# A change to a kernel

A Trainium2 kernel in Tile for eight cores. Each change is traced through the code before it is run; then its result is given, and at the end why.

## The inputs

From the reference program:

~~~python
D_MODEL = 2048
BATCH = 1
SEQ = 512
DEPTH = 1
GRID_W = 64
ROPE_THETA = 10000.0
RMS_EPS = 1e-6
Q_BLOCK = 128
N_HEADS_A = 8
N_KV_A = 2
HEAD_DIM_A = 128
GROUPS_A = N_HEADS_A // N_KV_A
N_HEADS_B = 8
Q_LORA = 512
KV_LORA = 512
NOPE_DIM_B = 128
ROPE_DIM_B = 64
V_DIM_B = 128
QK_DIM_B = NOPE_DIM_B + ROPE_DIM_B
D_FF = ((8 * D_MODEL // 3 + 255) // 256) * 256
PLE_DIM = 256
COL_SIZES = (
    N_HEADS_A * HEAD_DIM_A,
    N_KV_A * HEAD_DIM_A,
    N_KV_A * HEAD_DIM_A,
    Q_LORA,
    KV_LORA,
    ROPE_DIM_B,
    D_MODEL,
    D_MODEL,
)
IN_COLS = sum(COL_SIZES)
SPLITS = tuple(int(s) for s in np.cumsum(COL_SIZES)[:-1])
kernel_name = "hybrid_gqa_mla_gated_encoder_block"
_drawn_inputs = setup_float32
def setup_float32(seed: int = 0) -> dict:
    key = jax.random.key(0)
    ks = jax.random.split(key, 32)
    f32 = jnp.float32
    def w(k, shape, fan_in):
        return jax.random.normal(k, shape, f32) * (fan_in ** -0.5)
    def gain(k, n):
        return 1.0 + 0.02 * jax.random.normal(k, (DEPTH, n), f32)
    return {
        "x": jax.random.normal(ks[0], (BATCH, SEQ, D_MODEL), f32),
        "p": jax.random.normal(ks[1], (DEPTH, BATCH, SEQ, PLE_DIM), f32),
        "g_mix": gain(ks[2], D_MODEL),
        "w_in": w(ks[3], (DEPTH, D_MODEL, IN_COLS), D_MODEL),
        "q_norm_a": gain(ks[4], HEAD_DIM_A),
        "k_norm_a": gain(ks[5], HEAD_DIM_A),
        "q_a_norm": gain(ks[6], Q_LORA),
        "w_q_b": w(ks[7], (DEPTH, Q_LORA, N_HEADS_B * QK_DIM_B), Q_LORA),
        "kv_a_norm": gain(ks[8], KV_LORA),
        "w_kv_b": w(ks[9], (DEPTH, KV_LORA, N_HEADS_B * (NOPE_DIM_B + V_DIM_B)), KV_LORA),
        "w_a_out": w(ks[10], (DEPTH, N_HEADS_A * HEAD_DIM_A, D_MODEL), N_HEADS_A * HEAD_DIM_A),
        "w_b_out": w(ks[11], (DEPTH, N_HEADS_B * V_DIM_B, D_MODEL), N_HEADS_B * V_DIM_B),
        "w_o": w(ks[12], (DEPTH, D_MODEL, D_MODEL), D_MODEL),
        "g_ffn": gain(ks[13], D_MODEL),
        "w_gate_up": w(ks[14], (DEPTH, D_MODEL, 2 * D_FF), D_MODEL),
        "w_down": w(ks[15], (DEPTH, D_FF, D_MODEL), D_FF),
        "g_ple": gain(ks[16], D_MODEL),
        "w_ple_gate": w(ks[17], (DEPTH, D_MODEL, D_MODEL), D_MODEL),
        "w_ple_proj": w(ks[18], (DEPTH, PLE_DIM, D_MODEL), PLE_DIM),
        "g_ple_post": gain(ks[19], D_MODEL),
        "g_final": 1.0 + 0.02 * jax.random.normal(ks[20], (D_MODEL,), f32),
    }
def setup_float32(seed=0):
    import zlib
    import numpy as np
    out = dict(_drawn_inputs(seed))
    spreads = {}
    factors = {'g_mix': 8.0,
     'q_norm_a': 8.0,
     'k_norm_a': 8.0,
     'q_a_norm': 8.0,
     'kv_a_norm': 8.0,
     'g_ffn': 4.1,
     'g_ple': 64.0,
     'g_ple_post': 55.248,
     'g_final': 8.263}
    for name, (base, spread) in spreads.items():
        noise = np.random.default_rng([zlib.crc32(name.encode()), seed]).standard_normal(out[name].shape)
        drawn = base * np.exp(spread * noise) if base else spread * noise
        out[name] = __import__('jax').numpy.asarray(drawn.astype(out[name].dtype))
    for name, factor in factors.items():
        out[name] = (out[name] * factor).astype(out[name].dtype)
    return out
def setup_inputs():
    return {k: jnp.asarray(v).astype(jnp.bfloat16) for k, v in setup_float32(0).items()}
~~~

## The kernel

This version passes the check below.

~~~python
import numpy as np
import concourse.bass as bass
from concourse import mybir
from concourse.libnrt import PhysicalAddress, get_dma_mask_from_physical, logical_to_physical_core_id
F32 = mybir.dt.float32
BF = mybir.dt.bfloat16
F16 = mybir.dt.float16
FR = mybir.dt.float32r
ALU = mybir.AluOpType
ACT = mybir.ActivationFunctionType
AX = mybir.AxisListType
EPS = 1e-6
ALL = ("core_a", "core_b", "hbm")
def input_shard_spec():
    return {
        "w_q_b": (None, None, ALL),
        "w_kv_b": (None, None, ALL),
        "w_a_out": (None, None, ALL),
        "w_b_out": (None, None, ALL),
        "w_o": (None, None, ALL),
        "w_down": (None, None, ALL),
        "w_ple_gate": (None, None, ALL),
        "w_ple_proj": (None, None, ALL),
        "g_ffn": (None, ALL),
        "g_ple": (None, ALL),
        "g_ple_post": (None, ALL),
        "g_final": (ALL,),
    }
def rope_tables():
    row = np.repeat(np.arange(8, dtype=np.float32), 64)
    col = np.tile(np.arange(64, dtype=np.float32), 8)
    def cs(d):
        half = d // 2
        inv = (1.0 / (np.float32(10000.0) ** (np.arange(0, half, 2, dtype=np.float32) / half))).astype(np.float32)
        a = np.stack([row[:, None] * inv[None], col[:, None] * inv[None]], 1).astype(np.float32)
        return np.cos(a), np.sin(a)
    ca, sa = cs(128)
    cb, sn = cs(64)
    cbf = np.stack([cb, cb], 2).reshape(512, 64)
    sbf = np.stack([-sn, sn], 2).reshape(512, 64)
    t = np.concatenate([ca.reshape(512, 64), sa.reshape(512, 64), cbf, sbf], 1).astype(np.float32)
    return t.reshape(4, 128, 256).transpose(1, 0, 2).reshape(128, 1024).copy()
def kernel(tc, ins, outs):
    nc = tc.nc
    out = outs[0]
    G8 = [list(range(8))]
    V, A, T, P, SY = nc.vector, nc.scalar, nc.tensor, nc.gpsimd, nc.sync
    pid = nc.partition_id()
    rope_d = nc.inline_tensor(rope_tables(), name="rope_c")
    ET = mybir.EngineType
    sync_dep = lambda a, b, why: tc.add_manual_dep(
        a.ins, b.ins.name, mybir.DependencyInfo(mybir.DependencyClass.Sync, mybir.DependencyReason.DATA), reason=why
    )
    with (
        tc.sbuf_pool(name="main", bufs=1) as mp,
        tc.psum_pool(name="ps", bufs=8) as pp,
        tc.manual_schedule(engines={ET.PE, ET.Activation, ET.DVE, ET.Pool, ET.SP}),
    ):
        cnt = [0]
        wpool = [None]
        def sb(shape, dt, name, pool=None):
            return (pool or mp).tile(shape, dt, name=name)
        def wk(shape, dt, tag):
            cnt[0] += 1
            return wpool[0].tile(shape, dt, name=f"{tag}{cnt[0]}", tag=tag)
        def bank(shape, dt=F32):
            cnt[0] += 1
            return pp.tile(shape, dt, name=f"ps{cnt[0]}", tag="b")
        chain = []
        def load(dst, src, after=None, depth=2):
            i = SY.dma_start(dst, src)
            if len(chain) >= depth:
                sync_dep(i, chain[-depth], "load throttle")
            if after is not None:
                sync_dep(i, after, "load after exchange")
            chain.append(i)
            return i
        s1cm = tc.sbuf_pool(name="s1", bufs=1, side="right")
        s1 = s1cm.__enter__()
        w1cm = tc.sbuf_pool(name="w1", bufs=2, side="right")
        w1 = w1cm.__enter__()
        wpool[0] = w1
        s0cm = tc.sbuf_pool(name="s0", bufs=1)
        s0 = s0cm.__enter__()
        big = sb([128, 6 * 4096], F16, "big")
        off = [0]
        def carve(shape, dt):
            n = int(np.prod(shape[1:])) * mybir.dt.size(dt) // 2
            ap = big[:, off[0] : off[0] + n]
            off[0] += n
            assert off[0] <= 6 * 4096
            if dt != F16:
                ap = ap.bitcast(dt)
            return ap if len(shape) == 2 else ap.rearrange("p (a b) -> p a b", a=shape[1])
        wz = sb([128, 512], BF, "wz", s0)
        V.memset(wz[:], 0.0)
        actw = sb([128, 1], F32, "actw")
        xs = sb([128, 1024], BF, "xs", s0)
        xq = pid // 2
        xh = pid % 2
        identf = sb([128, 128], F32, "identf")
        grow = sb([16, 128], BF, "grow", s0)
        growl = sb([8, 128], BF, "growl", s0)
        rope = carve([128, 4, 256], F32)
        SY.dma_start(rope, rope_d[:, :].rearrange("p (t c) -> p t c", t=4))
        SY.dma_start(xs[:], ins["x"][0, bass.ds(xq * 128, 128), bass.ds(xh * 1024, 1024)])
        A.dma_start(grow[:], ins["g_mix"][0].rearrange("(a p) -> a p", p=128))
        A.dma_start(growl[0:4, :], ins["q_a_norm"][0].rearrange("(a p) -> a p", p=128))
        A.dma_start(growl[4:8, :], ins["kv_a_norm"][0].rearrange("(a p) -> a p", p=128))
        onesf = sb([128, 128], F32, "onesf")
        V.memset(onesf[:], 1.0)
        P.affine_select(identf[:], onesf[:], [[-1, 128]], ALU.is_equal, 0.0, base=0, channel_multiplier=1)
        A.activation(actw[:], wz[:, 0:1], ACT.Exp)
        gqk = sb([128, 2, 128], BF, "gqk", s1)
        warm = bank([128, 512])
        for _ in range(10):
            T.matmul(warm[:], wz[:, 0:128], wz[:], start=True, stop=True)
        win = ins["w_in"][0].rearrange("(k p) c -> p k c", p=128)
        wtq = sb([128, 16, 128], BF, "wtq", s0)
        wtk = sb([128, 16, 72], BF, "wtk", s0)
        wl = sb([128, 16, 128], BF, "wl", s0)
        wg = carve([128, 16, 512], BF)
        wgA = wg.rearrange("p (h k) c -> p h k c", h=2)
        winA = win.rearrange("p (h k) c -> p h k c", h=2)
        def load_wgA(q):
            return [(wgA[:, h, q * 4 : q * 4 + 4, 0:256], winA[:, h, q * 4 : q * 4 + 4, bass.ds(pid * 256 + 2624, 256)]) for h in range(2)]
        for d, src in load_wgA(0):
            SY.dma_start(d, src)
        wlA = wl[:].rearrange("p (h k) c -> p h k c", h=2)
        def load_wl(q):
            return [(wlA[:, h, q * 4 : q * 4 + 4, :], winA[:, h, q * 4 : q * 4 + 4, bass.ds(pid * 128 + 1536, 128)]) for h in range(2)]
        for d, src in load_wl(0):
            chain.append(SY.dma_start(d, src))
        xTp = [carve([128, 8, 256], F16) for _ in range(4)]
        xo = sb([128, 4, 256], BF, "xo")
        wq = sb([128, 4, 192], BF, "wq", s1)
        wkv = sb([128, 4, 256], BF, "wkv", s1)
        mhalf = sb([128, 16], F32, "mhalf")
        P.memset(mhalf[:], -0.5)
        grows = sb([128, 4, 256], BF, "grows")
        ringA = [sb([128, 4096], F16, f"ringA{h}") for h in range(2)]
        ringB = [sb([128, 4224], F16, "ringB0"), sb([128, 4608], F16, "ringB1")]
        rA = [ringA[q // 2][:, (q % 2) * 2048 : (q % 2) * 2048 + 2048].rearrange("p (s c) -> p s c", s=8) for q in range(4)]
        rB = [ringB[q // 2][:, (q % 2) * 2048 : (q % 2) * 2048 + 2048].rearrange("p (s c) -> p s c", s=8) for q in range(4)]
        lg = ringB[0][:].rearrange("p (s c) -> p s c", s=8)
        tmg = ringB[1][:].bitcast(F32).rearrange("p (s c) -> p s c", s=8)
        sst_shape = lambda i, q: (8, 2 if i == 2 else 1)
        sst = [[sb([128, *sst_shape(i, q)], F32, f"sst{i}{q}") for q in range(4)] for i in range(3)]
        sse_g = sb([128, 8, 4], F32, "sse_g")
        ssk_g = sb([128, 8, 4], F32, "ssk_g")
        actg = [[big[:, (h * 3 + g) * 4096 : (h * 3 + g + 1) * 4096].rearrange("p (s c) -> p s c", s=8) for g in range(3)] for h in range(2)]
        for q in range(4):
            V.memset(sst[2][q][:], 0.0)
        cc1 = tc.collective(
            replica_groups=G8,
            shared_outs=[sse_g[:], ringA[0][:], ringA[1][:], ringB[0][:], ringB[1][:]]
            + [a[:] for b in sst for a in b]
            + [ssk_g[:]]
            + [big[:, 6 * 4096 - 2 : 6 * 4096]],
            sems=48,
        )
        cc = cc1.__enter__()
        sems = list(cc.sems)
        def bcast(dst, src):
            s = sems.pop(0)
            if src.dtype == F16:
                dst, src = dst.bitcast(mybir.dt.uint16), src.bitcast(mybir.dt.uint16)
            inc = cc.remote_dma_broadcast_einops(dst, src, remote_sem=s, repeat="R p f -> S p R f")
            cc.wait_inc(s, inc, acquire=[dst])
        def send0(*pairs):
            s = sems.pop(0)
            for arm in tc.SwitchCoreId([ET.Pool], n=256):
                r = arm.logical % 8
                phys = [logical_to_physical_core_id(arm.logical - r + i, arm.node_id_4, trn_type="TRN2") for i in range(8)]
                masks = [get_dma_mask_from_physical(p, phys[0]) for p in phys]
                to = PhysicalAddress.from_phys(phys[0], node_id=arm.node_id_4)
                for dst, src in pairs:
                    cc.remote_dma(dst[:, r, :], src, remote_sem=s, pid=to.pnc, routing_id=to.rid, dma_engine_mask=masks[r])
                if r == 0:
                    cc.wait_inc(s, len(pairs) * sum(m.bit_count() for m in masks), acquire=[dst for dst, _ in pairs])
        onesr = sb([128, 128], FR, "onesr")
        V.tensor_copy(onesr[:], onesf[:])
        onesb = sb([128, 1], BF, "onesb")
        V.memset(onesb[:], 1.0)
        identb = sb([128, 128], BF, "identb")
        V.tensor_copy(identb[:], identf[:])
        ident = sb([128, 128], F16, "ident")
        V.tensor_copy(ident[:], identf[:])
        dg = sb([128, 4, 128], FR, "diag")
        def rstd(dst, ss, n, cols):
            P.tensor_scalar(dst, ss, 1.0 / n, EPS, op0=ALU.mult, op1=ALU.add)
            P.tensor_tensor(dst, dst, mhalf[:, 0:cols], op=ALU.pow)
        def row_diag(rcols, n):
            for t in range(n):
                V.tensor_scalar(dg[:, t, :], identf[:], rcols[:, t : t + 1], None, op0=ALU.mult)
        def row_bcast(dst, n):
            ps = bank([128, 512])
            T.matmul(ps[:, 0 : n * 128], onesr[:], dg[:, 0:n, :].rearrange("p t c -> p (t c)"), start=True, stop=True)
            A.copy(dst, ps[:, 0 : n * 128])
        gcol = sb([128, 24], F32, "gcol")
        glat = sb([128, 1], F32, "glat")
        gps = bank([128, 1024], BF)
        T.transpose(gps[:, 0:16], grow[:], identb[0:16, 0:16])
        V.tensor_copy(gcol[:, 0:16], gps[:, 0:16])
        ssx = sb([128, 4], F32, "ssx")
        tmq = sb([128, 4, 128], F32, "tmq", s1)
        tmo = sb([128, 4, 72], F32, "tmo", s1)
        sqa = sb([128, 256], F32, "sqa", s0)
        lps = bank([128, 512])
        gps01 = [bank([128, 512]) for _ in range(2)]
        gx = sb([128, 8], F32, "gx", s0)
        V.tensor_copy(gx[:], gcol[:, bass.ds(xh * 8, 8)])
        xsT = sb([128, 4, 256], F16, "xsT", s0)
        for j in range(4):
            ps = bank([128, 1024], BF)
            for i in range(2):
                T.transpose(ps[:, i * 128 : (i + 1) * 128], xs[:, (2 * j + i) * 128 : (2 * j + i + 1) * 128], identb[:])
            if j % 2 == 0:
                V.tensor_tensor(
                    xsT[:, j, :].rearrange("p (k c) -> p k c", k=2),
                    ps[:, 0:256].rearrange("p (k c) -> p k c", k=2),
                    gx[:, 2 * j : 2 * j + 2].unsqueeze(2).broadcast_to([128, 2, 128]),
                    op=ALU.mult,
                )
            else:
                for i in range(2):
                    ev = A.activation(xsT[:, j, i * 128 : (i + 1) * 128], ps[:, i * 128 : (i + 1) * 128], ACT.Copy, scale=gx[:, 2 * j + i : 2 * j + i + 1])
            bcast(xTp[j], xsT[:, j, :])
        for _ in range(12):
            T.matmul(warm[:], wz[:, 0:128], wz[:], start=True, stop=True)
        for d, src in load_wl(1):
            load(d, src, after=ev, depth=4)
        load(xo[:], ins["x"][0, :, bass.ds(pid * 256, 256)].rearrange("(t p) c -> p t c", p=128), depth=4)
        for i, n in enumerate(("q_norm_a", "k_norm_a")):
            SY.dma_start(gqk[:, i, :], ins[n][0:1, :].broadcast_to([128, 128]))
        load(wtk[:, :, 0:64], win[:, :, bass.ds(pid * 64 + 1024, 64)], depth=4)
        load(wtk[:, :, 64:72], win[:, :, bass.ds(pid * 8 + 2560, 8)], depth=4)
        for d, src in load_wgA(1):
            load(d, src, depth=4)
        wtqA = wtq[:].rearrange("p (h k) c -> p h k c", h=2)
        for h in range(2):
            load(wtqA[:, h], winA[:, h, :, bass.ds(pid * 128, 128)], depth=5)
        xTv = [x.rearrange("p (t h) (i c) -> p t h i c", t=4, i=2) for x in xTp]
        def xrhs(k):
            return xTv[(k % 8) // 2][:, :, k // 8, k % 2, :]
        def xtile(k, t):
            return xTv[(k % 8) // 2][:, t, k // 8, k % 2, :]
        ks = [h * 8 + 2 * j + i for j in range(4) for h in range(2) for i in range(2)]
        def lat_mm(p):
            for k in ks[p * 4 : p * 4 + 4]:
                T.matmul(lps[:], wl[:, k, :], xrhs(k), start=(k == ks[0]), stop=(k == ks[-1]))
        def gate_mm(ps, g, k0, n):
            for k in ks[k0 : k0 + n]:
                T.matmul(ps[:], wg[:, k, g * 128 : (g + 1) * 128], xrhs(k), start=(k == ks[0]), stop=(k == ks[-1]))
        lout = sb([128, 528], F16, "lout", s1)
        sqz = sb([128, 512], BF, "sqz", s1)
        for p in range(4):
            if p < 2:
                gate_mm(gps01[0], 0, p * 4, 4)
                gate_mm(gps01[1], 1, p * 4, 4)
            lat_mm(p)
            if p == 0:
                T.transpose(gps[:, 16:24], growl[:], identb[0:8, 0:8])
                V.tensor_copy(gcol[:, 16:24], gps[:, 16:24])
                V.tensor_copy(glat[:], gcol[:, bass.ds(pid + 16, 1)])
        for t in range(4):
            V.tensor_tensor_reduce(
                out=sqa[:], in0=xo[:, t, :], in1=xo[:, t, :], scale=1.0, scalar=0.0, op0=ALU.mult, op1=ALU.add,
                accum_out=lout[:, 520 + 2 * t : 522 + 2 * t].bitcast(F32),
            )
        A.activation(lout[:, 0:512], lps[:], ACT.Copy, scale=glat[:])
        A.activation(sqz[:], lps[:], ACT.Square)
        def gate_chunks(g, n=4):
            ps = [gps01[g] if g < 2 else None]
            def mk(k0):
                def f():
                    if k0 == 0:
                        ps[0] = bank([128, 512])
                    gate_mm(ps[0], g, k0, n)
                return f
            def ev():
                z = wk([128, 512], F16, "gz")
                V.tensor_tensor(z[:], ps[0][:], RX[:], op=ALU.mult)
                A.activation(sig[:, g, :], z[:], ACT.Tanh, scale=0.5)
            return [mk(k0) for k0 in range(0, 16, n)], ev
        g0, g0e = gate_chunks(0)
        g1, g1e = gate_chunks(1, 2)
        g2, g2e = gate_chunks(2, 2)
        g3, g3e = gate_chunks(3, 2)
        def tm_group(dst, w, copy):
            ps = bank([128, 512])
            n = dst.shape[2]
            for t in range(4):
                for k in range(16):
                    T.matmul(ps[:, t * n : t * n + n], xtile(k, t), w[:, k, :], start=(k == 0), stop=(k == 15))
            copy(dst, ps[:, 0 : 4 * n].rearrange("p (t c) -> p t c", t=4))
        gn = sb([128, 2, 128], BF, "gn", s1)
        rpA = rope[:, :, 0:64].rearrange("p t (h d) -> p t h d", h=2)
        rpAs = rope[:, :, 64:128].rearrange("p t (h d) -> p t h d", h=2)
        ctB = rope[:, :, 128:192]
        stB = rope[:, :, 192:256]
        v5 = lambda a: a.rearrange("p t (h x d) -> p t h x d", h=2, x=2)
        ctA = [carve([128, 4, 128], F32) for _ in range(2)]
        stA = [carve([128, 4, 128], F32) for _ in range(2)]
        def tables_a(i, xs_=(0, 1)):
            for x in xs_:
                for h in range(2):
                    o = h * 64 + x * 32
                    oo = h * 64 + (1 - x) * 32
                    V.tensor_tensor(ctA[i][:, :, o : o + 32], rpA[:, :, h, :], gqk[:, i, o : o + 32].unsqueeze(1).broadcast_to([128, 4, 32]), op=ALU.mult)
                    gsrc = gn if x == 0 else gqk
                    V.tensor_tensor(stA[i][:, :, o : o + 32], rpAs[:, :, h, :], gsrc[:, i, oo : oo + 32].unsqueeze(1).broadcast_to([128, 4, 32]), op=ALU.mult)
        rx = sb([128, 4], F32, "rx")
        rx2 = sb([128, 4], F32, "rx2")
        ssp = bank([128, 512])
        for t in range(4):
            T.matmul(ssp[:, t : t + 1], sqz[:, t * 128 : (t + 1) * 128], onesb[:], start=True, stop=True)
        ev = V.tensor_copy(lout[:, 512:520].bitcast(F32), ssp[:, 0:4])
        bcast(lg, lout[:])
        load(wq[:], ins["w_q_b"][0].rearrange("(k p) c -> p k c", p=128), after=ev, depth=5)
        tm_group(tmo[:], wtk, A.copy)
        for f in g0[2:]:
            f()
        ssko = sb([128, 4], F32, "ssko")
        ssjk = sb([128, 64], F32, "ssjk", s1)
        bcast(tmg, tmo[:].rearrange("p t c -> p (t c)"))
        sent = cc.last_trigger
        for t in range(4):
            ev = A.activation(ssjk[:], tmo[:, t, 0:64], ACT.Square, accum_out=ssko[:, t : t + 1])
            if t == 0:
                load(wkv[:], ins["w_kv_b"][0].rearrange("(k p) c -> p k c", p=128), after=ev, depth=4)
        bcast(ssk_g[:], ssko[:])
        V.tensor_scalar(gn[:], gqk[:], -1.0, None, op0=ALU.mult)
        tables_a(1)
        tables_a(0)
        psq = bank([128, 512])
        for h in range(2):
            for t in range(4):
                for k in range(h * 8, h * 8 + 8):
                    T.matmul(psq[:, t * 128 : t * 128 + 128], xtile(k, t), wtq[:, k, :], start=(k == 0 and t == 0), stop=(k == 15 and t == 3))
        A.copy(tmq[:], psq[:].rearrange("p (t c) -> p t c", t=4))
        ssl = sb([128, 2, 4], F32, "ssl")
        ssv = lg[:, :, 512:520].bitcast(F32).rearrange("p (a s) t -> p a t s", a=2)
        rl = sb([128, 2, 4], F32, "rl")
        sB = sb([128, 4], F32, "sB")
        nsB = sb([128, 4], F32, "nsB")
        rl8 = rl[:].rearrange("p a t -> p (a t)")
        rxi = []
        def rx_chain():
            rxi.append(V.tensor_reduce(ssx[:], lg[:, :, 520:528].bitcast(F32).rearrange("p s t -> p t s"), axis=AX.X, op=ALU.add))
            V.tensor_reduce(ssl[:], ssv, axis=AX.X, op=ALU.add)
            rstd(rx[:], ssx[:], 2048, 4)
            P.tensor_tensor(rx2[:], rx[:], rx[:], op=ALU.mult)
            row_diag(rx, 4)
        def rl_chain():
            P.tensor_tensor(rl[:], ssl[:], rx2[:].unsqueeze(1).broadcast_to([128, 2, 4]), op=ALU.mult)
            rstd(rl8, rl8, 512, 8)
            P.tensor_tensor(rl[:], rl[:], rx[:].unsqueeze(1).broadcast_to([128, 2, 4]), op=ALU.mult)
            P.tensor_scalar(sB[:], rl[:, 0, :], 192.0**-0.5, None, op0=ALU.mult)
            P.tensor_scalar(nsB[:], rl[:, 0, :], -(192.0**-0.5), None, op0=ALU.mult)
        s0cm.__exit__(None, None, None)
        wgucm = tc.sbuf_pool(name="wgup", bufs=1)
        wgup = wgucm.__enter__()
        m1cm = tc.sbuf_pool(name="m1", bufs=1, reuse_waits="tile")
        m1 = m1cm.__enter__()
        wmcm = tc.sbuf_pool(name="wm", bufs=2, reuse_waits="tile")
        wm = wmcm.__enter__()
        wgu = [sb([128, 2, 16, 256], BF, f"wgu{i}", wgup) for i in range(2)]
        wpp = sb([128, 2, 256], BF, "wpp", m1)
        wa = sb([128, 8, 256], BF, "wa", m1)
        wb = sb([128, 8, 256], BF, "wb", m1)
        wo = sb([128, 16, 256], BF, "wo", m1)
        sig = sb([128, 4, 512], F16, "sig", m1)
        pin = sb([128, 4, 256], BF, "pin", s1)
        rx_chain()
        for q in range(2):
            for h in range(2):
                load(wgA[:, h, q * 4 : q * 4 + 4, 256:512], winA[:, h, q * 4 : q * 4 + 4, bass.ds(pid * 256 + 4672, 256)], after=rxi[0], depth=6)
        load(pin[:], ins["p"][0, 0].rearrange("(t p) c -> p t c", p=128), depth=4)
        load(wpp[:], ins["w_ple_proj"][0].rearrange("(k p) c -> p k c", p=128), depth=4)
        for i, n in enumerate(("g_ffn", "g_ple", "g_ple_post")):
            SY.dma_start(grows[:, i, :], ins[n][0:1, :].broadcast_to([128, 256]))
        SY.dma_start(grows[:, 3, :], ins["g_final"].rearrange("(o c) -> o c", o=1).broadcast_to([128, 256]))
        load(wa[:], ins["w_a_out"][0].rearrange("(k p) c -> p k c", p=128), depth=4)
        load(wb[:], ins["w_b_out"][0].rearrange("(k p) c -> p k c", p=128), depth=4)
        wov = ins["w_o"][0].rearrange("(k p) c -> p k c", p=128)
        for q in range(2):
            load(wo[:, q * 8 : q * 8 + 8, :], wov[:, q * 8 : q * 8 + 8, :], depth=4)
        wguv = ins["w_gate_up"][0].rearrange("(k p) c -> p k c", p=128)
        def load_gu(j, i, depth, after=None, qs=(0, 1)):
            for q in qs:
                load(wgu[j][:, i, q * 8 : q * 8 + 8, :], wguv[:, q * 8 : q * 8 + 8, bass.ds(pid * 704 + (i * 5632 + j * 256), 256)], depth=depth, after=after)
        load_gu(0, 0, 4)
        load_gu(0, 1, 4)
        load_gu(1, 0, 2)
        RX = sb([128, 512], F32, "RX", s1)
        def do_rope(E, dst, src, ct, st, t1, t2):
            E.tensor_tensor(t1, src, ct, op=ALU.mult)
            for x in range(2):
                E.tensor_tensor(v5(t2)[:, :, :, x, :], v5(src)[:, :, :, 1 - x, :], v5(st)[:, :, :, x, :], op=ALU.mult)
            E.tensor_tensor(dst, t1, t2, op=ALU.add)
        def transpose4(dst, src, d):
            ps = bank([128, 1024], F16)
            for t in range(4):
                T.transpose(ps[0:d, t * 128 : (t + 1) * 128], src[:, t, :], ident[:])
            A.copy(dst, ps[0:d, 0:512])
        def scale_chain(dst, ss, n):
            P.tensor_tensor(dst, ss, rx2[:], op=ALU.mult)
            rstd(dst, dst, n, 4)
            P.tensor_tensor(dst, dst, rx[:], op=ALU.mult)
        rp1 = carve([128, 4, 128], F32)
        rp2 = carve([128, 4, 128], F32)
        qr = sb([128, 4, 128], F16, "qr", s1)
        ssq = sb([128, 4], F32, "ssq")
        junk = sb([128, 128], F32, "junk", s1)
        for t in range(4):
            A.activation(junk[:], tmq[:, t, :], ACT.Square, accum_out=ssq[:, t : t + 1])
        sA = sb([128, 4], F32, "sA")
        nsA = sb([128, 4], F32, "nsA")
        rl_chain()
        do_rope(V, qr[:], tmq[:], ctA[0], stA[0], rp1, rp2)
        qTA = sb([128, 512], F16, "qTA", s1)
        kTA = sb([128, 512], F16, "kTA", s1)
        kpT = sb([64, 512], F16, "kpT", s1)
        qnT = sb([128, 512], F16, "qnT", s1)
        qpe = sb([128, 4, 64], F32, "qpe", s1)
        qpr = sb([128, 4, 64], F16, "qpr", s1)
        qpT = sb([64, 512], F16, "qpT", s1)
        kvB = sb([128, 4, 256], F16, "kvB", s1)
        knB = kvB[:, :, 0:128]
        vB = kvB[:, :, 128:256]
        knT = sb([128, 512], F16, "knT", s1)
        pr1 = sb([128, 4, 64], F32, "pr1", s1)
        pr2 = sb([128, 4, 64], F32, "pr2", s1)
        ps = bank([128, 4, 128])
        for t in range(4):
            for k in range(4):
                T.matmul(ps[:, t, 0:64], lg[:, k, t * 128 : (t + 1) * 128], wq[:, k, 128:192], start=(k == 0), stop=(k == 3))
        psq = ps
        ps = bank([128, 512])
        for k in range(4):
            T.matmul(ps[:], wq[:, k, 0:128], lg[:, k, 0:512], start=(k == 0), stop=(k == 3))
        A.copy(qnT[:], ps[:])
        for f in g1[4:7]:
            f()
        transpose4(qTA[:], qr, 128)
        tg = tmg.rearrange("p s (t c) -> p s t c", t=4)
        g4 = pid // 4
        kA = sb([128, 4, 128], F32, "kA", s1)
        kvps = {}
        def kv_proj(t2):
            ps = bank([128, 2, 256])
            for t in range(2):
                tt = t2 * 2 + t
                for k in range(4):
                    T.matmul(ps[:, t, :], lg[:, 4 + k, tt * 128 : (tt + 1) * 128], wkv[:, k, :], start=(k == 0), stop=(k == 3))
            kvps[t2] = ps
        def kv_ev(t2):
            ps = kvps[t2]
            for t in range(2):
                tt = t2 * 2 + t
                A.activation(kvB[:, tt, :], ps[:, t, :], ACT.Copy, scale=rl[:, 1, tt : tt + 1])
        kv_proj(0)
        kv_ev(0)
        g1[7]()
        kv_proj(1)
        ssk = sb([128, 4], F32, "ssk")
        rk = sb([128, 4], F32, "rk")
        V.tensor_copy(kA[:].rearrange("p t (s c) -> p t s c", s=2), tg[:, bass.ds(g4 * 2, 2), :, 0:64].rearrange("p s t c -> p t s c"))
        V.tensor_reduce(ssk[:], ssk_g[:, bass.ds(g4 * 2, 2), :].rearrange("p s t -> p t s"), axis=AX.X, op=ALU.add)
        scale_chain(rk[:], ssk[:], 128)
        scale_chain(sA[:], ssq[:], 128)
        P.tensor_scalar(nsA[:], sA[:], -(128.0**-0.5), None, op0=ALU.mult)
        P.tensor_scalar(sA[:], sA[:], 128.0**-0.5, None, op0=ALU.mult)
        kr = sb([128, 4, 128], F16, "kr", s1)
        krr = sb([128, 4, 64], F32, "krr", s1)
        kpr = sb([128, 4, 64], F16, "kpr", s1)
        vA = sb([128, 4, 128], F16, "vA", s1)
        do_rope(V, kA[:], kA[:], ctA[1], stA[1], rp1, rp2)
        V.tensor_tensor(kr[:], kA[:], rk[:].unsqueeze(2).broadcast_to([128, 4, 128]), op=ALU.mult)
        V.tensor_copy(qpe[:], psq[:, :, 0:64])
        do_rope(P, qpr[:], qpe[:], ctB, stB, pr1[:], pr2[:])
        P.tensor_copy(krr[:].rearrange("p t (s c) -> p t s c", s=8), tg[:, :, :, 64:72].rearrange("p s t c -> p t s c"))
        do_rope(P, krr[:], krr[:], ctB, stB, pr1[:], pr2[:])
        P.tensor_tensor(kpr[:], krr[:], rx[:].unsqueeze(2).broadcast_to([128, 4, 64]), op=ALU.mult)
        transpose4(kTA[:], kr, 128)
        kv_ev(1)
        oout = [sb([128, 2, 128], F16, f"oout{q}", m1) for q in range(4)]
        units = [(0, 0), (0, 1), (0, 2), (0, 3), (1, 0), (1, 1), (1, 2), (1, 3)]
        st = [dict() for _ in units]
        pes = [sb([128, 512], F16, f"pe{i}", s1) for i in range(4)]
        ums = sb([128, 8], F32, "ums")
        unb = sb([128, 8], F32, "unb")
        urs = sb([128, 8], F32, "urs")
        def u_score(i):
            hd, qt = units[i]
            q0 = qt * 128
            ps = st[i]["ps"] = bank([128, 512])
            if hd == 0:
                T.matmul(ps[:], qTA[:, q0 : q0 + 128], kTA[:], start=True, stop=True)
            else:
                T.matmul(ps[:], qnT[:, q0 : q0 + 128], knT[:], start=True, stop=False)
                T.matmul(ps[:], qpT[:, q0 : q0 + 128], kpT[:], start=False, stop=True)
        def u_exp(i):
            hd, qt = units[i]
            s_, ns_ = (sA, nsA) if hd == 0 else (sB, nsB)
            ps, c = st[i]["ps"], slice(i, i + 1)
            V.reduce_max(ums[:, c], ps[:], axis=AX.X)
            V.tensor_tensor(unb[:, c], ums[:, c], ns_[:, qt : qt + 1], op=ALU.mult)
            A.activation(pes[i % 4][:], ps[:], ACT.Exp, bias=unb[:, c], scale=s_[:, qt : qt + 1], accum_out=urs[:, c])
        def u_dq(i):
            rc = wk([128, 1], F32, "rc")
            V.reciprocal(rc[:], urs[:, i : i + 1])
            dq = st[i]["dq"] = wk([128, 128], F16, "dq")
            V.tensor_scalar(dq[:], ident[:], rc[:], None, op0=ALU.mult)
        def u_transpose(i):
            dq = st[i]["dq"]
            ps = st[i]["pt_ps"] = bank([128, 4, 128])
            for k in range(4):
                T.matmul(ps[:, k, :], pes[i % 4][:, k * 128 : (k + 1) * 128], dq[:], start=True, stop=True)
        def u_ptcopy(i):
            pt = st[i]["pt"] = wk([128, 4, 128], F16, "pt")
            (V.tensor_copy if i in (1, 2, 7) else A.copy)(pt[:], st[i]["pt_ps"][:])
        def u_pv(i):
            hd, qt = units[i]
            po = bank([128, 512])
            v = vA if hd == 0 else vB
            for k in range(4):
                T.matmul(po[:, 0:128], v[:, k, :], st[i]["pt"][:, k, :], start=(k == 0), stop=(k == 3))
            A.copy(oout[qt][:, hd, :], po[:, 0:128])
            if hd == 1:
                bcast(rA[qt], oout[qt][:].rearrange("p h c -> p (h c)"))
        pT = sb([128, 2, 512], BF, "pT", s1)
        eg = sb([128, 4, 256], F32, "eg")
        esq = sb([128, 256], BF, "esq", s1)
        sse = sb([128, 4], F32, "sse")
        eps_ = []
        def e_transpose():
            for c in range(2):
                ps = bank([128, 1024], BF)
                for t in range(4):
                    T.transpose(ps[:, t * 128 : (t + 1) * 128], pin[:, t, c * 128 : (c + 1) * 128], identb[:])
                eps_.append(ps)
        def e_copy():
            for c in range(2):
                V.tensor_copy(pT[:, c, :], eps_[c][:, 0:512])
        epj = []
        def e_proj():
            for t in range(4):
                if t % 2 == 0:
                    epj.append(bank([128, 512]))
                for k in range(2):
                    T.matmul(epj[-1][:, (t % 2) * 256 : (t % 2) * 256 + 256], pT[:, k, t * 128 : (t + 1) * 128], wpp[:, k, :], start=(k == 0), stop=(k == 1))
        def e_ev():
            for t in range(4):
                ps = epj[t // 2][:, (t % 2) * 256 : (t % 2) * 256 + 256]
                A.activation(esq[:], ps, ACT.Square, accum_out=sse[:, t : t + 1])
                V.tensor_tensor(eg[:, t, :], ps, grows[:, 2, :], op=ALU.mult)
        g2[0]()
        u_score(0)
        u_score(1)
        g2[1]()
        u_exp(0)
        u_exp(1)
        for s in range(2):
            V.tensor_tensor(vA[:, :, s * 64 : s * 64 + 64], tg[:, bass.ds(g4 * 2 + (4 + s), 1), :, 0:64].rearrange("p s t c -> p (s t) c"), rx[:].unsqueeze(2).broadcast_to([128, 4, 64]), op=ALU.mult)
        g2[2]()
        u_score(2)
        u_dq(0)
        g2[3]()
        u_transpose(0)
        u_ptcopy(0)
        u_exp(2)
        u_score(3)
        u_dq(1)
        u_exp(3)
        g2[4]()
        g2[5]()
        u_transpose(1)
        u_ptcopy(1)
        u_dq(2)
        u_pv(0)
        transpose4(knT[:], knB, 128)
        transpose4(kpT[:], kpr, 64)
        transpose4(qpT[:], qpr, 64)
        g2[6]()
        g2[7]()
        u_transpose(2)
        u_ptcopy(2)
        row_bcast(RX[:], 4)
        u_pv(1)
        g0e()
        fillers = {2: g3[0:2], 3: g3[2:4], 4: g3[4:6], 5: [e_transpose, g3[6], g3[7]]}
        for i in range(2, 6):
            u_score(i + 2)
            if i > 2:
                u_transpose(i)
                u_ptcopy(i)
            u_dq(i + 1)
            u_exp(i + 2)
            for f in fillers[i]:
                f()
            if i < 4:
                (g1e, g2e)[i - 2]()
            u_pv(i)
            if i == 5:
                e_copy()
        u_transpose(6)
        u_dq(7)
        u_transpose(7)
        u_ptcopy(6)
        u_ptcopy(7)
        e_proj()
        u_pv(6)
        u_pv(7)
        load_gu(1, 1, 2, cc.last_trigger, (0,))
        g3e()
        e_ev()
        wpool[0] = wm
        mout = [sb([128, 2, 128], F16, f"mout{q}", m1) for q in range(4)]
        h1 = sb([128, 4, 256], F32, "h1")
        hout = [sb([128, 256], F16, f"hout{q}") for q in range(4)]
        ssc = sb([128, 12], F32, "ssc")
        def merge(q):
            tok = slice(q * 128, q * 128 + 128)
            ps = bank([128, 2, 2, 128])
            for c in range(2):
                for i, w in enumerate((wa, wb)):
                    for r in range(8):
                        T.matmul(ps[:, c, i, :], w[:, r, c * 128 : (c + 1) * 128], rA[q][:, r, i * 128 : i * 128 + 128], start=(r == 0), stop=(r == 7))
            u1 = wk([128, 2, 128], F32, "mu1")
            V.scalar_tensor_tensor(u1[:], sig[:, 0:2, tok], 1.0, ps[:, :, 0, :], op0=ALU.add, op1=ALU.mult)
            u2 = wk([128, 2, 128], F32, "mu2")
            V.scalar_tensor_tensor(u2[:], sig[:, 2:4, tok], 1.0, ps[:, :, 1, :], op0=ALU.add, op1=ALU.mult)
            V.tensor_tensor(mout[q][:], u1[:], u2[:], op=ALU.add)
            bcast(rB[q], mout[q][:].rearrange("p c t -> p (c t)"))
        def send_h(stage, q, h, grow_i, ring):
            col = stage * 4 + q
            hg = wk([128, 256], F16, "hg")
            V.tensor_tensor(hg[:], h, grows[:, grow_i, :], op=ALU.mult)
            jk = wk([128, 256], BF, "hsq")
            A.activation(jk[:], h, ACT.Square, accum_out=ssc[:, col : col + 1])
            def pe():
                ps = bank([128, 1024], F16)
                for c in range(2):
                    T.transpose(ps[:, c * 128 : (c + 1) * 128], hg[:, c * 128 : (c + 1) * 128], ident[:])
                bcast(sst[stage][q][:], ssc[:, col : col + 1])
                V.tensor_copy(hout[q][:], ps[:, 0:256])
                bcast(ring, hout[q][:])
            return pe
        def wo_mm(q, mid=None):
            ps = bank([128, 512])
            for k in range(16):
                T.matmul(ps[:, 0:256], rB[q][:, k // 2, (k % 2) * 128 : (k % 2) * 128 + 128], wo[:, k, :], start=(k == 0), stop=(k == 15))
                if k == 9 and mid:
                    mid()
            V.scalar_tensor_tensor(h1[:, q, :], ps[:, 0:256], 0.5, xo[:, q, :], op0=ALU.mult, op1=ALU.add)
            return send_h(0, q, h1[:, q, :], 0, rA[q])
        nss = sb([128, 12], F32, "nss")
        nrr = sb([128, 12], F32, "nrr")
        nj = sb([128, 16], F32, "nj")
        def norm_ss(stage, q, m=1.0):
            col = stage * 4 + q
            w = sst_shape(stage, q)[1] * 8
            V.tensor_tensor_reduce(
                out=nj[:, 0:w], in0=sst[stage][q][:].rearrange("p s o -> p (s o)"), in1=onesf[:, 0:w], scale=m / 2048, scalar=m * EPS,
                op0=ALU.mult, op1=ALU.add, accum_out=nss[:, col : col + 1],
            )
        def norm_pow(stage, q, n=1):
            col = stage * 4 + q
            P.tensor_tensor(nrr[:, col : col + n], nss[:, col : col + n], mhalf[:, 0:n], op=ALU.pow)
        merge(0)
        merge(1)
        merge(2)
        bcast(sse_g[:], sse[:])
        merge(3)
        w1cm.__exit__(None, None, None)
        s1cm.__exit__(None, None, None)
        s2cm = tc.sbuf_pool(name="s2", bufs=1, side="right", reuse_waits="tile")
        s2 = s2cm.__enter__()
        wgu2 = sb([128, 16, 384], BF, "wgu2", s2)
        wdn = sb([128, 8, 5, 256], BF, "wdn", s2)
        wdn5 = sb([128, 4, 256], BF, "wdn5", s2)
        pe = wo_mm(0)
        pe = wo_mm(1, pe)
        pe = wo_mm(2, pe)
        pe = wo_mm(3, pe)
        norm_ss(0, 0)
        norm_ss(0, 1)
        norm_pow(0, 0, 2)
        row_diag(nrr[:, 0:2], 2)
        sset = sb([128, 4], F32, "sset")
        re = sb([128, 4], F32, "re")
        aout = [[None] * 3 for h in range(2)]
        def gu_w(j, i, k):
            if j < 4:
                return wgu[j // 2][:, i, k, (j % 2) * 128 : (j % 2) * 128 + 128]
            return wgu2[:, k, i * 128 : i * 128 + 128]
        def up_mm(hf, j, mid=None):
            hg = ringA[hf][:].rearrange("p (q s c) -> p q s c", q=2, s=8)
            ps = bank([128, 2, 2, 128])
            for i in range(2 if j < 5 else 1):
                for k in range(16):
                    w = gu_w(j, i, k) if j < 5 else wgu2[:, k, 256:384]
                    T.matmul(ps[:, i, :, :], w, hg[:, :, k // 2, (k % 2) * 128 : (k % 2) * 128 + 128], start=(k == 0), stop=(k == 15))
                    if mid and i == 0 and k == 9:
                        mid()
            return ps
        def up_ev(hf, j, ps, R):
            if j % 2 == 0:
                aout[hf][j // 2] = wk([128, 2, 256], F16, "aout")
            ao = aout[hf][j // 2]
            gu = wk([128, 2, 256], F32, "gu")
            if j < 5:
                n = 128
                V.tensor_tensor(gu[:], ps[:].rearrange("p i q t -> p i (q t)"), R[:].unsqueeze(1).broadcast_to([128, 2, 256]), op=ALU.mult)
            else:
                n = 64
                V.memset(ao[64:128, 1, :], 0.0)
                A.copy(gu[0:64, 1, :], ps[64:128, 0, :, :].rearrange("p q t -> p (q t)"))
                V.tensor_tensor(gu[0:64, 0, :], ps[0:64, 0, :, :].rearrange("p q t -> p (q t)"), R[0:64, :], op=ALU.mult)
                V.tensor_tensor(gu[0:64, 1, :], gu[0:64, 1, :], R[0:64, :], op=ALU.mult)
            th = wk([128, 256], F32, "th")
            A.activation(th[0:n], gu[0:n, 0, :], ACT.Tanh, scale=0.5)
            sg = wk([128, 256], F32, "sg")
            V.scalar_tensor_tensor(sg[0:n], th[0:n], 1.0, gu[0:n, 0, :], op0=ALU.add, op1=ALU.mult)
            V.tensor_tensor(ao[0:n, j % 2, :], sg[0:n], gu[0:n, 1, :], op=ALU.mult)
            if j % 2 == 1:
                bcast(actg[hf][j // 2], ao[:].rearrange("p j c -> p (j c)"))
        def pack5(hf):
            v = actg[hf][2].rearrange("p (i two) c -> p i two c", two=2)
            V.tensor_copy(v[64:128, :, 0, 256:512], v[0:64, :, 1, 256:512])
        R1 = [sb([128, 256], F32, f"R1{i}", s2) for i in range(2)]
        ps00 = up_mm(0, 0, pe)
        sent = cc.last_trigger
        row_bcast(R1[0][:], 2)
        load_gu(1, 1, 2, sent, (1,))
        for i in range(2):
            load(wgu2[:, :, i * 128 : i * 128 + 128], wguv[:, :, bass.ds(pid * 704 + (i * 5632 + 512), 128)], after=sent)
        for i in range(2):
            load(wgu2[:, :, 256 + i * 64 : 320 + i * 64], wguv[:, :, bass.ds(pid * 704 + (i * 5632 + 640), 64)])
        wdv = ins["w_down"][0].rearrange("(r f) c -> r f c", r=8)
        for r in range(8):
            load(wdn[:, r, :, :], wdv[r, 0:640].rearrange("(j p) c -> p j c", p=128))
        wd2 = wdv.rearrange("(i two) f c -> two f i c", two=2)
        for o in range(2):
            load(wdn5[o * 64 : o * 64 + 64, :, :], wd2[o, 640:704, :, :])
        wmcm.__exit__(None, None, None)
        m1cm.__exit__(None, None, None)
        s3cm = tc.sbuf_pool(name="s3", bufs=1)
        s3 = s3cm.__enter__()
        w2cm = tc.sbuf_pool(name="w2", bufs=2)
        w2 = w2cm.__enter__()
        wpool[0] = w2
        for hf in range(2):
            for j in range(6):
                ps = ps00 if hf == 0 and j == 0 else up_mm(hf, j)
                if hf == 1 and j == 0:
                    row_bcast(R1[1][:], 2)
                up_ev(hf, j, ps, R1[hf])
                if hf == 0 and j == 1:
                    norm_ss(0, 2)
                    norm_ss(0, 3)
                    norm_pow(0, 2, 2)
                if hf == 0 and j == 2:
                    row_diag(nrr[:, 2:4], 2)
                    V.tensor_reduce(sset[:], sse_g[:].rearrange("p s t -> p t s"), axis=AX.X, op=ALU.add)
                    rstd(re[:], sset[:], 2048, 4)
                    V.tensor_scalar(re[:], re[:], 0.5, None, op0=ALU.mult)
                if hf == 1 and j == 1:
                    pack5(0)
        wpg = sb([128, 16, 256], BF, "wpg", s3)
        load(wpg[:], ins["w_ple_gate"][0].rearrange("(k p) c -> p k c", p=128))
        h2 = sb([128, 4, 256], F32, "h2", s3)
        fout = [sb([128, 256], F16, f"fout{q}", s3) for q in range(4)]
        eg2 = sb([128, 4, 256], F16, "eg2", s3)
        wsum = sb([128, 4, 256], F16, "wsum", s3)
        for t in range(4):
            V.tensor_scalar(eg2[:, t, :], eg[:, t, :], re[:, t : t + 1], None, op0=ALU.mult)
        def ffn_down(q, mid=None):
            hf, t0 = q // 2, (q % 2) * 128
            ps = bank([128, 512])
            for j in range(5):
                for r in range(8):
                    o = (j % 2) * 256 + t0
                    T.matmul(ps[:, 0:256], actg[hf][j // 2][:, r, o : o + 128], wdn[:, r, j, :], start=(j == 0 and r == 0), stop=False)
                if j == 1 and mid:
                    mid()
            for i in range(4):
                T.matmul(ps[:, 0:256], actg[hf][2][:, 2 * i, 256 + t0 : 256 + t0 + 128], wdn5[:, i, :], start=False, stop=(i == 3))
            V.scalar_tensor_tensor(h2[:, q, :], ps[:, 0:256], 0.5, h1[:, q, :], op0=ALU.mult, op1=ALU.add)
            pe = send_h(1, q, h2[:, q, :], 1, rB[q])
            V.tensor_tensor(wsum[:, q, :], h2[:, q, :], eg2[:, q, :], op=ALU.add)
            return pe
        def ple_half(q, c):
            ps = bank([128, 512])
            for k in range(16):
                T.matmul(ps[:, 0:128], rB[q][:, k // 2, (k % 2) * 128 : (k % 2) * 128 + 128], wpg[:, k, c * 128 : c * 128 + 128], start=(k == 0), stop=(k == 15))
            return ps
        s3q = [sb([128, 2], F32, f"s3q{q}", s3) for q in range(4)]
        h3s = [sb([128, 256], F16, f"h3s{q}", s3) for q in range(4)]
        def ple_ev_half(q, c, ps, h3):
            x = slice(c * 128, c * 128 + 128)
            th = wk([128, 128], F16, "thh")
            A.activation(th[:], ps[:, 0:128], ACT.Tanh, scale=nrr[:, 4 + q : 5 + q])
            u = wk([128, 128], F16, "uh")
            V.tensor_tensor(u[:], th[:], eg2[:, q, x], op=ALU.mult)
            V.tensor_tensor(h3[:, x], u[:], wsum[:, q, x], op=ALU.add)
            V.tensor_tensor(fout[q][:, x], h3[:, x], grows[:, 3, x], op=ALU.mult)
            def sq():
                jk = wk([128, 128], F32, "hsqh")
                if c == 1:
                    A.activation(jk[:], h3[:, x], ACT.Square, accum_out=s3q[q][:, c : c + 1])
                else:
                    V.tensor_tensor_reduce(out=jk[:], in0=h3[:, x], in1=h3[:, x], scale=1.0, scalar=0.0, op0=ALU.mult, op1=ALU.add, accum_out=s3q[q][:, c : c + 1])
            return sq
        sqs = {}
        def ple_a(q, mid=None):
            ps = ple_half(q, 0)
            if mid:
                mid()
            sqs[q] = ple_ev_half(q, 0, ps, h3s[q])
        def ple_b(q, then=None):
            if q == 3:
                sqs[q]()
            sq = ple_ev_half(q, 1, ple_half(q, 1), h3s[q])
            if then:
                then()
            if q < 3:
                sqs[q]()
            sq()
            send0((rA[q], fout[q][:]), (sst[2][q][:], s3q[q][:]))
        def half_r(q):
            norm_ss(1, q, 4.0)
            norm_pow(1, q)
        def final_norm(q):
            norm_ss(2, q)
            norm_pow(2, q)
        fo = [big[:, q * 2048 : q * 2048 + 2048].bitcast(BF).rearrange("p (r c) -> p r c", r=8) for q in range(4)]
        def final(q, r0, r1, on_act=False):
            d, x, r = fo[q][:, r0:r1, :], rA[q][:, r0:r1, :], nrr[:, 8 + q : 9 + q]
            if on_act:
                A.activation(d, x, ACT.Copy, scale=r)
            else:
                V.tensor_scalar(d, x, r, None, op0=ALU.mult)
            SY.dma_start(out[0, q * 128 : q * 128 + 128, r0 * 256 : r1 * 256], d.rearrange("p r c -> p (r c)"))
        pe = ffn_down(0)
        for q in range(1, 4):
            pe = ffn_down(q, pe)
            if q == 1:
                pack5(1)
            if q == 2:
                half_r(0)
        half_r(1)
        ple_a(0, pe)
        ple_b(0)
        half_r(2)
        half_r(3)
        ple_a(1)
        ple_b(1)
        final_norm(0)
        ple_a(2)
        ple_b(2, lambda: final(0, 0, 3, on_act=True))
        final(0, 3, 8)
        norm_ss(2, 1)
        norm_pow(2, 1)
        ple_a(3)
        ple_b(3, lambda: final(1, 0, 2, on_act=True))
        final(1, 2, 8)
        final_norm(2)
        final(2, 0, 5)
        final(2, 5, 8, on_act=True)
        final_norm(3)
        final(3, 0, 3)
        final(3, 6, 8, on_act=True)
        final(3, 3, 6)
        cc1.__exit__(None, None, None)
        w2cm.__exit__(None, None, None)
        s3cm.__exit__(None, None, None)
        s2cm.__exit__(None, None, None)
        wgucm.__exit__(None, None, None)
~~~

## The check

Each version is built for the chip and then run in the instruction-level simulator with its race detector on. The run must end, and the outputs must be finite and agree with the reference within bounds. A version can fail by a data race, a semaphore race, a deadlock, NaN or inf, wrong values, a read of memory that it has not written, or a refusal by the build. The simulator fills memory that was never written with NaN and refuses most reads of bytes that still belong to an earlier tile. Tile gives a tile its slot at its first write; tiles of one tag take their slots in the order in which the code first writes them, while other ready work may be reordered; a deadlock over slots is found when the kernel is built. The race detector takes semaphore waits and drains, with what follows from them, as order. Queue order serves between TensorE's matmuls and transposes, except in the row-tile case below; on another engine it does not order a compute instruction's write after an earlier compute instruction's read, whatever the distance. It also counts as data races, when nothing orders them, two engines on one PSUM bank and 32-partition quadrant, reads included; two matmuls from different row tiles of one tiling mode into one bank and quadrant; and two Pool instructions in which different Q7 cores both read or both write the same 16 partitions, the cores being counted from each operand's start partition. A wait on an engine's compute instruction covers its earlier compute instructions. Most reads of SBUF or PSUM bytes last written under another tensor's name are refused, padding included.

## Change 1, to the kernel above

~~~diff
--- before.py
+++ after.py
@@ -263,11 +263,6 @@
                 T.transpose(gps[:, 16:24], growl[:], identb[0:8, 0:8])
                 V.tensor_copy(gcol[:, 16:24], gps[:, 16:24])
                 V.tensor_copy(glat[:], gcol[:, bass.ds(pid + 16, 1)])
-        for t in range(4):
-            V.tensor_tensor_reduce(
-                out=sqa[:], in0=xo[:, t, :], in1=xo[:, t, :], scale=1.0, scalar=0.0, op0=ALU.mult, op1=ALU.add,
-                accum_out=lout[:, 520 + 2 * t : 522 + 2 * t].bitcast(F32),
-            )
         A.activation(lout[:, 0:512], lps[:], ACT.Copy, scale=glat[:])
         A.activation(sqz[:], lps[:], ACT.Square)
         def gate_chunks(g, n=4):
~~~

### Trace

1. The diff has one hunk. It removes the loop `for t in range(4)` of four `V.tensor_tensor_reduce` instructions, which square `xo[:, t, :]`, write the products to `sqa`, and put row sums as F32 into `lout[:, 520 + 2 * t : 522 + 2 * t]`. Buffers touched: `xo` (read), `sqa` (scratch), `lout` columns 520 to 527. No PSUM bank, semaphore or pool tag appears in the hunk.

2. Who else writes `lout` columns 520 to 527? The tile is `lout = sb([128, 528], F16, "lout", s1)`. Its remaining writers are `A.activation(lout[:, 0:512], ...)`, covering 0 to 511, and `V.tensor_copy(lout[:, 512:520].bitcast(F32), ssp[:, 0:4])`, covering 512 to 519. With t = 0 the removed code wrote 520:522, with t = 1 522:524, and with t = 3 526:528. Columns 520 to 527, 16 bytes per partition, now have no writer. No memset of `lout` is printed.

3. Who reads them? `bcast(lg, lout[:])` sends all 528 columns. In `bcast`, an F16 source is viewed as uint16, and `cc.remote_dma_broadcast_einops(dst, src, ...)` reads the whole of it. This source read covers the eight unwritten columns on every core. It is the first read of those bytes under the name `lout`.

4. Might the bytes hold something from an earlier tile? `s1` is opened on the right side before `s0`, with bufs=1, and `lout` has its own name. The SBUF pools opened before `s0` are `main` on the left, then `s1` and `w1` on the right. Nothing printed closes a right-side pool before `lout` is first written, so its slot holds no earlier tile's data, and the bytes are never-written memory. The simulator fills such memory with NaN.

5. Does the DMA read itself get refused, or does the NaN travel? The check lists a read of memory that the version has not written as a failure, and it also says that never-written memory is filled with NaN. The explicit refusals are for bytes that still belong to an earlier tile or were last written under another tensor's name. These bytes fall under neither, having no last writer at all. On this wording the DMA would copy the NaN bit patterns, as uint16, into `lg[:, s, 520:528]` on all cores.

6. Following the value onward: `V.tensor_reduce(ssx[:], lg[:, :, 520:528].bitcast(F32)..., op=ALU.add)` adds eight slots per token. If the fill survives as NaN in the F32 view, `ssx` is NaN for all four columns. Then `rstd(rx[:], ssx[:], 2048, 4)` gives NaN, `rx2` is NaN, and `row_diag(rx, 4)` puts NaN into `dg`. From there `rl`, `sB`, `rk`, `sA`, `RX`, `vA` and the softmax all carry it, so the outputs cannot be finite. Should the fill be a pattern that is NaN in fp16 but not fp32, all-ones bytes would be NaN in both; 0x7e00 repeated would be finite in F32, but huge. The printed lines do not give the pattern.

7. Does the removal take away a wait? The removed instructions read `xo`, loaded by `load(xo[:], ...)`, and wrote `sqa`. `xo` is next read in `wo_mm` as an operand of `scalar_tensor_tensor`, and Tile adds a semaphore there. `sqa` has no other accessor, so it becomes an unwritten tile, and with a slot given only at first write it takes none. The load throttle `chain` is built from DMA entries, and the `after=ev` taken from `V.tensor_copy(lout[:, 512:520]...)` still exists. No deadlock follows.

8. Does the build object? A partly written tile is legal on its face: `lout` has writers, and the broadcast depends on them. Unused `sqa` adds no instruction. Shapes are unchanged, and the collective increments remain, since the `bcast` calls are unchanged.

9. Weighing: the fault is certain on every schedule, since nothing writes columns 520 to 527. The first event is the broadcast's read of never-written bytes; NaN in `ssx` is its consequence. The choice between G and E turns on whether the simulator stops at the DMA's read or at the first non-finite compute result. The check names NaN filling for never-written memory and refusal only for an earlier tile's bytes, so the unwritten bytes most plausibly show as NaN, in the broadcast data or in the reduction. The forecast is a failure by NaN, with an uninitialised-read report as the alternative.

Verdict before the run: it produces NaN or inf (chance of passing: 2 in 100).

### Result

The version read memory that it had not written, or went out of bounds.

~~~text
concourse.bass_interp.WorkerFailure: Worker process crashed during simulation: 5 (exit code 1), 6 (exit code 1), 7 (exit code 1), 8 (exit code 1)
Worker 5 raised RuntimeError: Attempt to read data for sbuf tensor lout_258 (id: 53) accessed memory that's partially uninitialized
(The other workers' errors are in this exception's `raised`, and on stderr.)
~~~

## Trying a fix

Steps 2 and 3 found this: the partially uninitialized `lout_258` on worker 5 is `lout` with columns 520 to 527 unwritten. A repair can write the four F32 sums of squares of `xo` before `bcast(lg, lout[:])`; ScalarE can do so and keep the `V` loop removed.

~~~diff
--- before.py
+++ after.py
@@ -264,4 +264,6 @@
                 V.tensor_copy(gcol[:, 16:24], gps[:, 16:24])
                 V.tensor_copy(glat[:], gcol[:, bass.ds(pid + 16, 1)])
+        for t in range(4):
+            A.activation(sqa[:], xo[:, t, :], ACT.Square, accum_out=lout[:, 520 + 2 * t : 522 + 2 * t].bitcast(F32))
         A.activation(lout[:, 0:512], lps[:], ACT.Copy, scale=glat[:])
         A.activation(sqz[:], lps[:], ACT.Square)
~~~

The four `accum_out` writes cover columns 520 to 527, so every byte that the broadcast reads has a writer and `ssx` again receives the row sums. `sqa` takes back its former space in `s0`. The `xo` load waits on nothing later on ScalarE, so no cycle arises. The new risk is an accumulator output through a bitcast view of an F16 tile, which the removed `V` loop also used; it is small. Chance of passing: 93 in 100.

The patched version passed the check.

The run confirms that the columns are written before the broadcast and that the outputs stay within the bounds; the patched version was not run on a chip. It cures the fault: the true sums are back, from ScalarE, and the `V` loop stays removed. It puts four instructions back in place of the four removed, on ScalarE, which must now have `xo` before it copies `lps` out. The printed lines show no other place to mend.

## Why change 1 failed

The deciding rule comes from the check and the message: most reads that take in bytes nothing wrote, this broadcast's read of `lout` among them, stop the run at that read, even where the rest of the tile is written. Before the change the four `accum_out` writes closed the gap.

A chip would be harmed (not run): whatever bytes lay there would stand in for the sum of squares in `ssx`, then `rx` and everything scaled by it.

The trace in hindsight. The failure and its cause were forecast rightly; the way it shows was not. Steps 2 and 3 decided it, and both hold on that point. Step 5 is false in "the DMA would copy the NaN bit patterns": the read was refused. Step 9 is false where it says that the check names "refusal only for an earlier tile's bytes": the check's list also names "a read of memory that it has not written". Step 6 followed values that the run never reached, under fill patterns that, as it says, the printed lines do not give. The result settles the doubt left open in step 5, refusal against propagation, for a read of a partly unwritten tile by name. Steps 7 and 8 agree with the run, which got past the build. The patched version passed, so the check found no second fault behind this one.

To carry over. When a change removes a producer that fills only part of a tile, list the column ranges of the remaining writers and compare them with the range of every later read, a whole-tile broadcast in particular. In this run the read of the uncovered part was reported at the read, before any NaN could travel.
